# A change to a kernel

A Trainium2 kernel in Tile. Each change is traced through the code before it is run; then its result is given, and at the end why.

## The inputs

From the reference program:

~~~python
D_MODEL = 1024
BATCH = 1
SEQ = 1024
DEPTH = 1
DEC_BATCH = 8
DEC_SEQ = 1
PAST_LEN = 1024
PAGE_SIZE = 128
HEAD_DIM = 64
NSA_HEADS = 8
NSA_KV_HEADS = 2
NSA_REP = NSA_HEADS // NSA_KV_HEADS
CMP_LEN = 32
CMP_STRIDE = 16
SEL_LEN = 64
SEL_TOPK = 16
WINDOW = 512
Q_BLOCK = 128
ROPE_THETA = 10000.0
GDN_HEADS = 4
GDN_DK = 128
GDN_DV = 128
CONV_W = 4
GDN_CHUNK = 64
NSA_Q_W = NSA_HEADS * HEAD_DIM
NSA_KV_W = NSA_KV_HEADS * HEAD_DIM
GDN_QK_W = GDN_HEADS * GDN_DK
GDN_V_W = GDN_HEADS * GDN_DV
GDN_CONV_CH = 2 * GDN_QK_W + GDN_V_W
MIX_W = NSA_Q_W + GDN_V_W
IN_W = NSA_Q_W + 6 * NSA_KV_W + 3 * NSA_HEADS + GDN_CONV_CH + GDN_V_W + 2 * GDN_HEADS
_FF_RAW = -(-8 * D_MODEL // 3)
D_FF = -(-_FF_RAW // 256) * 256
NEG = -1e30
SEL_BONUS = 1e4
EPS = 1e-6
kernel_name = 'hybrid_nsa_gdn_decode_step'
F32 = jnp.float32
_drawn_inputs = setup_inputs
def setup_inputs(seed: int = 0) -> dict:
    key = jax.random.key(seed)
    ks = jax.random.split(key, 20)
    n_pages = PAST_LEN // PAGE_SIZE
    n_pool = DEC_BATCH * n_pages * 5 // 4
    w_buf = min(WINDOW, PAST_LEN)
    G, dh = NSA_KV_HEADS, HEAD_DIM
    nrm = jax.random.normal
    page_table = jax.random.permutation(ks[0], n_pool)[:DEC_BATCH * n_pages].reshape(DEC_BATCH, n_pages).astype(jnp.int32)
    return {
        'x_prompt': nrm(ks[1], (BATCH, SEQ, D_MODEL), F32),
        'x_sample': nrm(ks[2], (DEC_BATCH, DEC_SEQ, D_MODEL), F32),
        'cache_nsa_kv': nrm(ks[3], (DEPTH, n_pool, PAGE_SIZE, 4, G, dh), F32),
        'cache_nsa_win': nrm(ks[4], (DEPTH, DEC_BATCH, w_buf, 2, G, dh), F32),
        'state_gdn_S': 0.1 * nrm(ks[5], (DEPTH, DEC_BATCH, GDN_HEADS, GDN_DK, GDN_DV), F32),
        'state_gdn_conv': nrm(ks[6], (DEPTH, DEC_BATCH, CONV_W - 1, GDN_CONV_CH), F32),
        'page_table': page_table,
        'norm_mix': 1.0 + 0.02 * nrm(ks[7], (DEPTH, D_MODEL), F32),
        'w_in': nrm(ks[8], (DEPTH, D_MODEL, IN_W), F32) * D_MODEL ** -0.5,
        'nsa_cmp_pe': 0.1 * nrm(ks[9], (DEPTH, 2, CMP_LEN, dh), F32),
        'nsa_cmp_w': nrm(ks[10], (DEPTH, 2, CMP_LEN, dh, dh), F32) * (CMP_LEN * dh) ** -0.5,
        'gdn_conv_w': 0.5 * nrm(ks[11], (DEPTH, CONV_W, GDN_CONV_CH), F32),
        'gdn_a_log': jnp.log(jax.random.uniform(ks[12], (DEPTH, GDN_HEADS), F32, 1.0, 16.0)),
        'gdn_dt_bias': jnp.log(jnp.expm1(jax.random.uniform(ks[13], (DEPTH, GDN_HEADS), F32, 0.001, 0.1))),
        'gdn_norm': 1.0 + 0.02 * nrm(ks[14], (DEPTH, GDN_DV), F32),
        'w_out': nrm(ks[15], (DEPTH, MIX_W, D_MODEL), F32) * MIX_W ** -0.5,
        'norm_ffn': 1.0 + 0.02 * nrm(ks[16], (DEPTH, D_MODEL), F32),
        'w_gate_up': nrm(ks[17], (DEPTH, D_MODEL, 2 * D_FF), F32) * D_MODEL ** -0.5,
        'w_down': nrm(ks[18], (DEPTH, D_FF, D_MODEL), F32) * D_FF ** -0.5,
        'norm_final': 1.0 + 0.02 * nrm(ks[19], (D_MODEL,), F32),
    }
def setup_inputs(seed=0):
    import zlib
    import numpy as np
    out = dict(_drawn_inputs(seed))
    spreads = {}
    factors = {'gdn_norm': 6.652, 'norm_ffn': 4.133, 'norm_final': 2.824}
    for name, (base, spread) in spreads.items():
        noise = np.random.default_rng([zlib.crc32(name.encode()), seed]).standard_normal(out[name].shape)
        drawn = base * np.exp(spread * noise) if base else spread * noise
        out[name] = __import__('jax').numpy.asarray(drawn.astype(out[name].dtype))
    for name, factor in factors.items():
        out[name] = (out[name] * factor).astype(out[name].dtype)
    return out
~~~

## The kernel

This version passes the check below. Parts that the changes do not touch are left out, as marked.

~~~python
from contextlib import ExitStack
from itertools import chain
import numpy as np
import concourse.bass as bass
import concourse.tile as tile
from concourse import mybir
from concourse._compat import with_exitstack
F32 = mybir.dt.float32
F32R = mybir.dt.float32r
BF = mybir.dt.bfloat16
I32 = mybir.dt.int32
AF = mybir.ActivationFunctionType
OP = mybir.AluOpType
AX = mybir.AxisListType
D = 1024
T = 1024
NB = 8
NT = T + NB
CH = 344
FF = 2816
EPS = 1e-6
NEG = -1e30
PSUM = bass.MemoryType.PSUM
DRAM = bass.MemoryType.DRAM
ID, ONE, UIN, GSM, C2S, SEL, IDX, GE = 0, 128, 256, 384, 512, 528, 544, 560
BM, SB, MD, MW, MC, CW = 561, 565, 568, 696, 824, 1336
def _constants():
# ... lines 28 to 44 left out
    for b in range(8):
        end = np.arange(64)[None, :] * 16 + 31
        c[:, MC + 64 * b:MC + 64 * b + 64] = np.where(end > 128 * b + i[:, None], NEG, 0.0)
    inv = (10000.0 ** (-np.arange(32) * 2.0 / 64)).astype(np.float32)
    pos = np.minimum(np.arange(NT), T).astype(np.float32)
    ang = (pos[:, None] * inv[None, :]).astype(np.float64)
    co, si = np.cos(ang).astype(np.float32), np.sin(ang).astype(np.float32)
    rope = np.concatenate([co, co, si, -si], axis=1)
# ... lines 53 to 60 stand in the diff
    ld, send = nc.sync.dma_start, nc.sync.dma_start
    y_p, y_s, kv_p, win_p, S_p, conv_p, kv_s, win_s, S_s, conv_s = O
    xp = A['x_prompt'][0]
    xs = A['x_sample'].rearrange("b t d -> (b t) d")
    w_in = A['w_in'][0]
# ... lines 66 to 70 left out
    def pool(name, bufs=1, side="left", space=None):
        kw = {"space": space} if space is not None else {"side": side}
        return tc.tile_pool(name=name, bufs=bufs, reuse_waits="tile", **kw)
    dram = ctx.enter_context(tc.tile_pool(name="dram", bufs=1, space=DRAM))
    con = ctx.enter_context(pool("con"))
    q_scr = dram.tile([T, 512], F32, name="q_scr")
    w_scr = dram.tile([512, 256], F32, name="w_scr")
    c_scr = dram.tile([12, 128, T], F32, name="c_scr")
    z_scr = dram.tile([4, 128, T], F32, name="z_scr")
    u_scr = dram.tile([128, 32, 128], F32, name="u_scr")
    k_scr = dram.tile([8, 128, 2560], F32, name="k_scr")
    x_scr = dram.tile([2, 128, 32, 32], F32, name="x_scr")
# ... lines 83 to 90 stand in the diff
        tag = ALIAS.get(tag, tag) if tag not in ps_bufs else tag
        if tag == "g":
            return psg.tile([128, 512], F32, name="g", bufs=2)
        return ps_now[0].tile([128, 512], F32, name=tag, bufs=ps_bufs[tag])
    def psum_phase(p, **bufs):
        ps_now[0] = p
        ps_bufs.clear()
        ps_bufs.update(bufs)
    def schedule(*streams):
        clock = 0.0
        live = [[0.0, None, g] for g in streams]
        while live:
# ... lines 103 to 106 left out
            step = next(x[2], live)
# ... lines 108 to 114 left out
    def split(h, l, src):
        S.copy(h, src)
        V.tensor_tensor(l, src, h.bitcast(F32), op=OP.subtract)
    class Stores(list):
        def __init__(self, dma=None):
            self.dma = dma or send
        def flush(self):
            while self:
                self.dma(*self.pop(0))
        def put(self, dst, src):
            self.append((dst, src))
# ... lines 126 to 144 left out
    be = mp.tile([128, 9, 4], F32, name="be")
# ... lines 146 to 158 left out
        for _ in range(3):
# ... lines 160 to 166 left out
        S.activation(e, e, AF.Exp, scale=-1.0)
        s1, z2, r1 = (pool.tile(shape, F32, name=n) for n in ("sp1", "sp2", "spr"))
        V.tensor_scalar(s1, e, 2.0, None, op0=OP.add)
        V.reciprocal(s1, s1)
        V.tensor_tensor(s1, s1, e, op=OP.mult)
        V.tensor_tensor(z2, s1, s1, op=OP.mult)
# ... lines 173 to 175 left out
        V.scalar_tensor_tensor(r1, r1, 1.0, s1, op0=OP.add, op1=OP.mult)
        V.tensor_scalar(e, x, 0.0, None, op0=OP.max)
        V.scalar_tensor_tensor(r1, r1, 2.0, e, op0=OP.mult, op1=OP.add)
# ... lines 179 to 194 left out
        last = pc.tile([128, 12, 11], F32, name="last", bufs=1)
# ... lines 196 to 230 left out
        wh = pc.tile([128, 8, 128], F32R, name="ch_h")
        wl = pc.tile([128, 8, 128], F32R, name="ch_l")
        raw = pc.tile([128, 8, 128], F32, name="ch_raw")
        ld(raw, w_in[:, col:col + 128].rearrange("(k p) c -> p k c", p=128))
        S.copy(wh, raw)
        G.tensor_tensor(wl, raw, wh.bitcast(F32), op=OP.subtract)
# ... lines 237 to 245 left out
        p1 = left.enter_context(pool("p1", 1, "right"))
# ... lines 247 to 281 left out
        anchor, raws = [None], []
# ... lines 283 to 285 left out
                raw = raws[-1].tile([128, 352], F32, name="wraw", bufs=8 if len(raws) == 1 else 5)
# ... lines 287 to 290 left out
                h = pw.tile([128, 352], F32R, name="wh", bufs=10)
                l = pw.tile([128, 352], F32R, name="wl", bufs=10)
# ... lines 293 to 378 left out
        first = ExitStack()
# ... lines 380 to 439 left out
        V.tensor_scalar(be, be, 1.0, None, op0=OP.add)
# ... lines 441 to 451 left out
        V.tensor_tensor(kgs, pt, gc, op=OP.subtract)
# ... lines 453 to 455 left out
    HB = [128, 4, 128]
    def sumsq(gw, pv, tag):
        sq = gw.tile(HB, F32, name="sq", bufs=1)
        S.activation(sq, pv, AF.Square)
        ss = gw.tile([128, 4], F32, name=tag + "ss")
        V.tensor_reduce(out=ss, in_=sq, op=OP.add, axis=AX.X)
        V.tensor_scalar(ss, ss, EPS, None, op0=OP.add)
# ... lines 463 to 480 left out
        G.affine_select(out=dc, in_=dc, compare_op=OP.is_ge, fill=0.0, base=0,
                        pattern=[[0, 4], [1, 128]], channel_multiplier=-1)
# ... lines 483 to 499 left out
        X = gw.tile([128, 32, 32], F32, name="X", bufs=1)
# ... lines 501 to 534 left out
            def both(lhs, rhs, then):
                for n in range(2):
                    p = four(lambda o, h: mm(o, lhsT=lhs[n][:, h], rhs=rhs[n][:, h], start=True, stop=True))
                    then(n, p)
# ... lines 539 to 543 left out
            Y, XTn, Xn, Z = tiles("Y"), tiles("XTn"), tiles("Xn"), tiles("Z")
# ... lines 545 to 614 left out
        t0 = slice(128 * c, 128 * c + 128)
# ... lines 616 to 621 left out
        ke, kg, kT, aq, qg = (pk[:, n] for n in range(5))
# ... lines 623 to 648 left out
        V.tensor_tensor(aq, p, aq, op=OP.mult)
        G.tensor_tensor(qg, q_, qg, op=OP.mult)
# ... lines 651 to 657 left out
        t0 = slice(128 * c, 128 * c + 128)
        p = four(outp, "tp")
        sq = gw.tile(HB, F32, name="sq", bufs=1)
        S.activation(sq, p, AF.Square)
        os_ = gw.tile([128, 4], F32, name="oss")
        V.tensor_reduce(out=os_, in_=sq, op=OP.add, axis=AX.X)
# ... lines 664 to 678 left out
        for src in range(2):
# ... lines 680 to 689 left out
        for src in range(2):
# ... lines 691 to 703 left out
        for src in range(2):
# ... lines 705 to 745 left out
    def mixers(tail):
        with pool("mid") as mid, pool("psb", space=PSUM) as ps:
            psum_phase(ps, S=3, X=2, O=1)
            rest = front()
            ckt_, cvn_, gsc_ = (mid.tile(sh, F32, name=n) for sh, n in
                                (([128, 9, 64], "ckt"), ([64, 9, 128], "cvn"), ([128, 8, 24], "gsc")))
            V.memset(ckt_[:, :, 63], 0.0)
            sv.update(ckt=ckt_, cvn=cvn_, gsc=gsc_)
            cw, cst = compress_setup(mid)
            def attention_main():
                yield lambda: "gdn" in start and "nat2" in start
                with pool("at", 2) as at:
                    with pool("ac", 1) as tmp:
                        yield from compress_prompt(tmp, cw, cst)
                    with pool("as", 1) as tmp:
                        for g in range(2):
                            start["stack", g] = yield from attention_stacks(at, tmp, g)
                    yield lambda: "nat" in start
                    start.update(free=1)
                    with pool("aq", 2) as aq, pool("aw", 2) as aw:
                        start.update(aq=aq, aw=aw)
                        yield lambda: done["P"] == 17
            start, done = {}, dict(Q=0, A=0, F=0, C=0, P=0, W=0)
# ... lines 769 to 775 stand in the diff
            neg = lg.tile([128, 8, 24], F32, name="neg")
            V.tensor_scalar(neg, gab[:, :8, :24], -1.0, None, op0=OP.mult)
            V.tensor_copy(sv['gsc'].rearrange("p i (g b h) -> p i g h b", g=2, b=3),
                          softplus(lg, neg, [128, 8, 24]).rearrange("p i (g h b) -> p i g h b", g=2, b=3))
        yield from gdn_prepare(start)
        yield from gdn_scan(start)
        start.update(gdn=1)
        yield lambda: "free" in start and done["C"] >= 1
        yield from sample_gdn()
        yield from sample_attention(cw, cst)
        hT = start["hT"] = residual_tiles(tail.enter_context(pool("ht", 1, "right")))
        rn = start["rn"] = tail.enter_context(pool("rn", 1, "right")).tile([128, 9], F32, name="rn")
        with pool("rs", 1, "right") as op:
# ... lines 789 to 799 stand in the diff
            yield lambda: "aq" in start and done["A"] >= u - 1 and done["C"] >= u - 3
            q = load_queries(start["aq"], g, i)
# ... lines 802 to 871 left out
        t0 = slice(128 * i, 128 * i + 128)
        qn = aw.tile([128, 4, 64], F32, name="qn")
# ... lines 874 to 877 left out
        qt = aw.tile([128, 512], F32R, name="qt_a", bufs=3)
        qo = aw.tile([128, 512], F32R, name="qo", bufs=3)
# ... lines 880 to 889 left out
        w0 = 128 * max(0, i - 4)
        return 128 * (i + 1), w0, 128 * (i + 1) - w0
    def score_maxima(aw, st, q, g, i):
        nk, w0, nw_ = window(i)
        md, mw, mc = maskb[:, 0:128], maskb[:, 128:256], maskb[:, 256 + 64 * i:320 + 64 * i]
        qt, qo = q
# ... lines 896 to 952 left out
        V.tensor_tensor(sm, sm, pw.bitcast(F32), op=OP.mult)
        s1, t1, z2, r1 = (aw.tile(sh, F32, name=n) for n in ("s1", "t1", "z2", "r1"))
        V.tensor_scalar(s1, sm, 1.0, None, op0=OP.add)
# ... lines 956 to 958 left out
        V.tensor_tensor(z2, t1, t1, op=OP.mult)
# ... lines 960 to 966 left out
        V.scalar_tensor_tensor(r1, r1, 1.0, t1, op0=OP.add, op1=OP.mult)
# ... lines 968 to 981 left out
        nk, w0, nw_ = window(i)
        md, mw, mc = maskb[:, 0:128], maskb[:, 128:256], maskb[:, 256 + 64 * i:320 + 64 * i]
        qt, qo = q
# ... lines 985 to 988 left out
        O = bank("O")
# ... lines 990 to 993 left out
        late = []
# ... lines 995 to 1016 left out
        t0 = slice(128 * i, 128 * i + 128)
# ... lines 1018 to 1036 left out
        sq = gw.tile([128, 64], F32, name="sg_sq", bufs=1)
        csf = cs[:, 0:8].rearrange("p m b -> p (m b)")
        V.tensor_tensor(sq, csf, csf, op=OP.mult)
# ... lines 1040 to 1050 left out
        V.tensor_tensor(qk, q_, k_, op=OP.mult)
# ... lines 1052 to 1078 left out
        V.tensor_tensor(vn, vn, bt, op=OP.mult)
        V.tensor_tensor(o, pv[:, :, 0], eg, op=OP.mult)
        V.tensor_tensor(qk, qk, vn, op=OP.mult)
        V.tensor_tensor(o, o, qk, op=OP.add)
# ... lines 1083 to 1097 left out
        sq = gw.tile([128, 32], F32, name="sg_sq2", bufs=1)
        of = o.rearrange("p h b -> p (h b)")
        V.tensor_tensor(sq, of, of, op=OP.mult)
# ... lines 1101 to 1105 left out
        V.tensor_tensor(of, of, ro, op=OP.mult)
        S.activation(zs, zs, AF.Silu)
        V.scalar_tensor_tensor(o, o, nw, zs, op0=OP.mult, op1=OP.mult)
# ... lines 1109 to 1116 left out
        G.iota(io, pattern=[[0, 1]], base=0, channel_multiplier=1)
# ... lines 1118 to 1141 left out
        V.tensor_scalar(gt, gt, 1.0, None, op0=OP.add)
# ... lines 1143 to 1162 left out
                ks = sw.tile([128, 1024], F32, name="ks", bufs=4)
# ... lines 1164 to 1191 left out
                kw = sw.tile([128, 512], F32, name="kw", bufs=4)
# ... lines 1193 to 1310 left out
    CUTS = ((0, 384), (384, 384), (768, 264))
# ... lines 1312 to 1315 left out
        at.tiles, at.pool = H, hp
        return at
    def residual(op, hT):
        for t in range(9):
# ... lines 1320 to 1324 left out
            for k4 in range(2):
                p = bank("g")
                pv = p.rearrange("p (k t) -> p k t", k=4)
                for k in range(4):
                    kk = 4 * k4 + k
# ... lines 1330 to 1349 stand in the diff
            out.append((k, h, l))
        return out
# ... lines 1352 to 1358 stand in the diff
        keep = Stores()
        for m in range(8):
            wh, wl = w.pop(0)
            p = bank("g")
            for i, (k, mh, ml) in enumerate(mix):
                for j, (x, y) in enumerate(((wh, mh), (wh, ml), (wl, mh))):
                    mm(p[:, :n], lhsT=x[:, k], rhs=y[:, :n], start=i == 0 and j == 0, stop=i == 7 and j == 2)
                if i % 2 and i < 7:
                    yield 0.96, OGAP
            V.tensor_tensor(hT(m, t0), hT(m, t0), p[:, :n], op=OP.add)
# ... lines 1369 to 1377 stand in the diff
        a0, n0 = CUTS[c]
# ... lines 1379 to 1388 stand in the diff
        v = op.tile([128, 3], F32, name="vo", bufs=1)
        V.memset(v, 1.0)
# ... lines 1391 to 1411 stand in the diff
        def parts(n, src):
            t = B[n]
            for k in (slice(0, 2), slice(2, 4)):
                S.copy(t[0][:, k], src[:, k])
                (G if k.start else V).tensor_tensor(t[1][:, k], src[:, k], t[0][:, k].bitcast(F32), op=OP.subtract)
                yield
        def sub(out, x, y):
# ... lines 1419 to 1434 stand in the diff
    W_GU = A['w_gate_up'][0]
    count = {"raw": 0, "si": 0}
    def ring(gw, kind, first, shape, dtype=F32):
        n = count[kind]
        count[kind] += 1
        return gw.tile(shape, dtype, name=f"q{first + n % 3}")
    def gu_raw(gw, k2, cols, slot=None):
        raw = gw.tile([128, 4, 256], F32, name=f"q{slot}") if slot else ring(gw, "raw", 7, [128, 4, 256])
        n = 256 // len(cols)
        for x, o in enumerate(cols):
            i = ld(raw[:, :, n * x:n * x + n], W_GU[512 * k2:512 * k2 + 512, o:o + n].rearrange("(k p) c -> p k c", p=128))
        return raw, i
    def wsplit(dst, src, eng=None):
# ... lines 1448 to 1479 stand in the diff
        for k2 in range(2):
            raw, i = gu_raw(gw, k2, (o,))
            r.append(raw)
        if u % 2 and u // 2 < NB:
            with tc.issue_after(i.ins):
                ld(win_s[u // 2, 0:511], win_c[u // 2, 1:512])
        return r
    WS, WL = (V, V), (V, G)
    def both(x, y):
        for _ in zip(x, y):
            yield
        yield from y
    def run(plan, n):
        for x in range(n):
# ... lines 1494 to 1524 stand in the diff
            tag, b = ORDER[n]
            new = (tag, q) not in banks
            if new:
                banks[tag, q] = bank(tag)
            p = banks[tag, q][:, :258]
            bh, bl = B[b]
            for k in range(nk):
                c = slice(128 * k, 128 * k + 128)
                for j, (x, y) in enumerate(((0, bh), (0, bl), (1, bh))):
                    mm(p, lhsT=w[n][:, x, c], rhs=y[:, k, 258 * q:258 * q + 258], start=new and k == 0 and j == 0,
                       stop=k == nk - 1 and j == 2, skip_group_check=True)
            yield q, n, p
            next(prep, None)
    SERIAL = [(q, n) for q in range(2) for n in range(7)]
    PAIRED = [(q, n) for n in range(7) for q in range(2)]
# ... lines 1540 to 1587 left out
    def combo(pools, b, x, shape, dtype=F32R):
        name = SLOT[b]
        return pools[name[0] == "T"].tile(shape, dtype, name=name + "hl"[x])
    def group_raw(gw, g):
        r = [gw.tile([128, NT], F32, name=f"q{x}") for x in range(4)]
        for x in range(4):
            ld(r[x], g_scr[1 + 4 * g + x])
        return r
    POOLED = ()
    def group_build(pools, r, g, C, spare=None):
        n1, n2 = slice(0, HN), slice(HN, NT)
        plan = {}
        def loc(x, t):
            return [r[x + k][:, t] for k in range(2)]
        b11, b12, b21, b22 = loc(0, n1), loc(0, n2), loc(2, n1), loc(2, n2)
        def part(step, b, src):
            def hi():
                c = combo(pools, b, g % 2, [128, 2, 2, HN])
                C[b] = c[:, 0], c[:, 1]
                for k in range(2):
                    S.copy(c[:, 0, k], src[k])
            def lo():
                for k in range(2):
                    (G if k and b in POOLED and g else V).tensor_tensor(
                        C[b][1][:, k], src[k], C[b][0][:, k].bitcast(F32), op=OP.subtract)
            plan.setdefault(step, []).append(hi)
            plan.setdefault(step + (1 if spare is not None else 3), []).append(lo)
        def sub(step, o, a, b, eng=G):
            def f():
                for k in range(2):
                    eng.tensor_tensor(o[k], a[k], b[k], op=OP.subtract)
            plan.setdefault(step, []).append(f)
        if spare is not None:
# ... lines 1621 to 1625 left out
            sub(8, b11, b22, t1, V)
            part(9, "T2", b11)
            part(10, (1, 0), b21)
            sub(11, b21, b21, b11)
            part(11, "T1", t1)
# ... lines 1631 to 1648 stand in the diff
        g, m = v // 4, v % 4
        ld(raw, A['w_down'][0, 128 + 512 * g:640 + 512 * g, 256 * m:256 * m + 256].rearrange("(k p) c -> p k c", p=128))
# ... lines 1651 to 1666 stand in the diff
        ld(gf, _ap(A['norm_final'], 0, [[0, 128], [1, D]]))
        for x, j in enumerate((0, 21)):
            for dst, b, src in ((gs, ((0, 0), "T3")[x], g_scr[j]),
                                (wd, ("T2", (1, 0))[x], A['w_down'][0, 128 * j:128 * j + 128])):
                n = src.shape[-1]
                raw = gw.tile([128, n], F32, name=f"q{2 * x + (dst is wd)}")
                ld(raw, src)
                t = combo(pools, b, 1, [128, 2, n])
                S.copy(t[:, 0], raw)
                G.tensor_tensor(t[:, 1], raw, t[:, 0].bitcast(F32), op=OP.subtract)
                dst.append((t[:, 0], t[:, 1]))
                yield
        yield gs, wd, gf
    def last_down(fw, pools, acc, gs, wd, gf):
        for t in (8, 0, 1, 2, 3, 4, 5, 6, 7):
            c0 = 128 * t if t < 8 else NT - 128
            y = combo(pools, ("T4", (1, 1))[t % 2], 1, [128, D], F32)
            p = ps_now[0].tile([128, 1024], F32, name="Y", bufs=3)
# ... lines 1685 to 1695 left out
            V.tensor_scalar(ss, ss, 1.0 / D, EPS, op0=OP.mult, op1=OP.add)
            rs = rsqrt(fw, ss, [128, 1], "y")
            V.scalar_tensor_tensor(y, p, rs, gf, op0=OP.mult, op1=OP.mult)
            if t < 8:
                ld(y_p[0, c0:c0 + 128], y)
# ... lines 1701 to 1743 stand in the diff
            keep = Stores()
            raws = pair_raw(gw, 1)
            C = [{} for _ in range(5)]
            for u in range(20):
                if u < 19:
                    w_next, a = unit_weights(gw, hT.pool, u + 1, raws)
                    prep = pair_weights(w_next, *a)
                    if u < 18:
                        raws = pair_raw(gw, u + 2)
                else:
# ... lines 1754 to 1757 left out
                    prep = both(pair_weights(w_next, *a[0]), group_build(pools, gr, 0, C[0], spare))
                if u % 2 == 0:
                    sis = gate_pair(gw, B, w, prep)
                else:
                    up_pair(tw, B, w, prep, sis, 1 + u // 2 * 2, keep)
                for _ in prep:
# ... lines 1764 to 1802 stand in the diff
            last_down(gw, pools, acc, *[x for x in last if x][0])
_INS = ['x_prompt', 'x_sample', 'cache_nsa_kv', 'cache_nsa_win', 'state_gdn_S', 'state_gdn_conv', 'page_table',
        'norm_mix', 'w_in', 'nsa_cmp_pe', 'nsa_cmp_w', 'gdn_conv_w', 'gdn_a_log', 'gdn_dt_bias', 'gdn_norm',
        'w_out', 'norm_ffn', 'w_gate_up', 'w_down', 'norm_final']
_OUTS = [(1, 1024, 1024), (8, 1, 1024), (1, 1, 1024, 4, 2, 64), (1, 1, 512, 2, 2, 64), (1, 1, 4, 128, 128),
         (1, 1, 3, 1536), (1, 8, 1, 4, 2, 64), (1, 8, 512, 2, 2, 64), (1, 8, 4, 128, 128), (1, 8, 3, 1536)]
def kernel(**inputs):
# ... lines 1810 to 1812 left out
    arrays, args = {}, {}
# ... lines 1814 to 1816 left out
    for name, a in data.items():
        arrays[f"in_{name}_dram"] = a
        args[name] = nc.dram_tensor(f"in_{name}_dram", a.shape, mybir.dt.from_np(a.dtype), kind="ExternalInput").ap()
# ... lines 1820 to 1824 left out
~~~

## The check

Each version is built for the chip and then run in the instruction-level simulator with its race detector on. The run must end, and the outputs must be finite and agree with the reference within bounds. A version can fail by a data race, a semaphore race, a deadlock, NaN or inf, wrong values, a read of memory that it has not written, or a refusal by the build. The simulator fills memory that was never written with NaN and refuses most reads of bytes that still belong to an earlier tile. Tile gives a tile its slot at its first write; tiles of one tag take their slots in the order in which the code first writes them, while other ready work may be reordered; a deadlock over slots is found when the kernel is built.

## Change 1, to the kernel above

~~~diff
--- before.py
+++ after.py
@@ -53,8 +53,18 @@
     return c, rope
 def _ap(a, off, pat):
     return bass.AP(tensor=a.tensor, offset=a.offset + off, ap=[list(p) for p in pat])
+class InOrder:
+    def __init__(self, tc, engine):
+        self.tc, self.engine = tc, engine
+    def __getattr__(self, name):
+        op = getattr(self.engine, name)
+        def issue(*args, **kw):
+            i = op(*args, **kw)
+            self.tc.keep_in_program_order(i)
+            return i
+        return issue
 @with_exitstack
-def hybrid_step(ctx, tc, A, O, phases=9, mix=None):
+def hybrid_step(ctx, tc, A, O):
     nc = tc.nc
     mm, tr = nc.tensor.matmul, nc.tensor.transpose
     V, S, G = nc.vector, nc.scalar, nc.gpsimd
@@ -83,8 +93,9 @@
     x2_scr = dram.tile([8, 128, 4, 128], F32, name="x2_scr")
     h_scr = dram.tile([8, 128, NT], F32, name="h_scr")
     g_scr = dram.tile([22, 128, NT], F32, name="g_scr")
-    m_scr = dram.tile([D, NT], F32, name="m_scr") if mix is None else mix
-    psg = ctx.enter_context(tc.tile_pool(name="psg", bufs=2, space=PSUM))
+    m_scr = dram.tile([D, NT], F32, name="m_scr")
+    psg_stack = ctx.enter_context(ExitStack())
+    psg = psg_stack.enter_context(tc.tile_pool(name="psg", bufs=2, space=PSUM))
     ps_now, ps_bufs = [None], {}
     ALIAS = {"mm": "X", "tp": "S", "gd": "g"}
     def bank(tag="mm"):
@@ -769,7 +780,7 @@
             schedule(rest(start), attention_main(), small_streams(cw, cst, start, done, tail), attention_post(start, done),
                      attention_queries(start, done), attention_offsets(start, done), attention_maxima(start, done),
                      attention_values(start, done))
-        return start["hT"], start["rn"], start["oq"], start["op"]
+        return start["hT"], start["rn"], start["oq"], start["op"], start["last"]
     def small_streams(cw, cst, start, done, tail):
         yield lambda: "k" in start
         with pool("lg", 1, "left") as lg:
@@ -789,11 +800,13 @@
             yield from residual(op, hT)
         op = start["op"] = tail.enter_context(ExitStack())
         op = start["oq"] = start["op"].enter_context(pool("oq", 1, "right"))
-        for c in range(3):
+        for c in range(2):
             last = max(u for u, (i, g) in enumerate(UNITS) if i < 3 * c + 3)
             yield from out_proj(op, hT, c, lambda: done["W"] > last)
-            if c < 2:
-                norm_stats(op, hT, rn, c)
+            for _ in norm_stats(op, hT, rn, c):
+                pass
+        start["last"] = ([out_weights(op, m) for m in range(2)], out_mix(op, 2, (4, 5, 6, 7)),
+                         [out_raw(op, m) for m in (2, 3)])
     UNITS = [(i, g) for i in (2,1,0,5,4,3,7,6) for g in range(2)]
     def attention_queries(start, done):
         for u, (i, g) in enumerate(UNITS):
@@ -1330,20 +1343,30 @@
                     tr(pv[:, k, :n].bitcast(F32R), x[:n, 128 * kk:128 * kk + 128], identr[:n, :n])
                 S.copy(hT.tiles[k4][:, :, c0:c0 + n], pv[:, :, :n])
                 yield 0.25, 0.5
-    def out_weights(op, c, m):
-        raw = op.tile([128, 8, 128], F32, name="woraw", bufs=2)
+    def out_raw(op, m, gw=None, slot=None):
+        raw = gw.tile([128, 8, 128], F32, name=f"q{slot}") if slot else op.tile([128, 8, 128], F32, name="woraw", bufs=2)
         ld(raw, A['w_out'][0, :, 128 * m:128 * m + 128].rearrange("(k p) c -> p k c", p=128))
-        wh = op.tile([128, 8, 128], F32R, name="woh", bufs=2)
-        wl = op.tile([128, 8, 128], F32R, name="wol", bufs=2)
+        return raw
+    def out_weights(op, m, raw=None, gw=None, slots=None, eng=None):
+        raw = out_raw(op, m) if raw is None else raw
+        if slots:
+            wh, wl = (gw.tile([128, 8, 128], F32R, name=f"q{x}") for x in slots)
+        else:
+            wh = op.tile([128, 8, 128], F32R, name="woh", bufs=2)
+            wl = op.tile([128, 8, 128], F32R, name="wol", bufs=2)
         S.copy(wh, raw)
-        (G if c < 2 else V).tensor_tensor(wl, raw, wh.bitcast(F32), op=OP.subtract)
+        (eng or G).tensor_tensor(wl, raw, wh.bitcast(F32), op=OP.subtract)
         return wh, wl
+    def mix_raw(op, c, k, name="mraw"):
+        a, n = CUTS[c]
+        raw = op.tile([128, 384], F32, name=name, bufs=2)
+        ld(raw[:, :n], m_scr[128 * k:128 * k + 128, a:a + n])
+        return raw
     def out_mix(op, c, ks):
-        a, n = CUTS[c]
+        n = CUTS[c][1]
         out = []
         for k in ks:
-            raw = op.tile([128, 384], F32, name="mraw", bufs=2)
-            ld(raw[:, :n], m_scr[128 * k:128 * k + 128, a:a + n])
+            raw = mix_raw(op, c, k)
             h = op.tile([128, 384], F32R, name="mh", bufs=8)
             l = op.tile([128, 384], F32R, name="ml", bufs=8)
             split(h[:, :n], l[:, :n], raw[:, :n])
@@ -1352,7 +1375,7 @@
     def out_proj(op, hT, c, ready):
         a, n = CUTS[c]
         t0 = slice(a, a + n)
-        w = [out_weights(op, c, m) for m in range(2)]
+        w = [out_weights(op, m) for m in range(2)]
         mix = out_mix(op, c, (4, 5, 6, 7))
         yield ready
         mix += out_mix(op, c, (0, 1, 2, 3))
@@ -1369,9 +1392,14 @@
             keep.flush()
             keep.put(h_scr[m][:, t0], hT(m, t0))
             if m < 6:
-                w.append(out_weights(op, c, m + 2))
+                w.append(out_weights(op, m + 2))
             yield 0.96, OGAP
         keep.flush()
+    def out_part(p, w, mix, ks, n):
+        for i in ks:
+            k, mh, ml = mix[i]
+            for j, (x, y) in enumerate(((0, mh), (0, ml), (1, mh))):
+                mm(p, lhsT=w[x][:, k], rhs=y[:, :n], start=i == 0 and j == 0, stop=i == 7 and j == 2)
     def pieces(c):
         return [(x, a, min(128, CUTS[c][1] - a)) for x, a in enumerate(range(0, CUTS[c][1], 128))]
     def norm_stats(op, hT, r, c):
@@ -1379,10 +1407,16 @@
         t0 = slice(a0, a0 + n0)
         acc = op.tile([128, 384], F32, name="sqo", bufs=2)
         S.activation(acc[:, :n0], hT(0, t0), AF.Square)
-        for m in range(1, 8):
-            sq = op.tile([128, 384], F32, name="mraw", bufs=2)
-            S.activation(sq[:, :n0], hT(m, t0), AF.Square)
-            (V if m % 2 or c == 2 else G).tensor_tensor(acc[:, :n0], acc[:, :n0], sq[:, :n0], op=OP.add)
+        yield
+        sq = []
+        for m in range(1, 9):
+            if m < 8:
+                sq.append(op.tile([128, 384], F32, name="mraw", bufs=2))
+                S.activation(sq[-1][:, :n0], hT(m, t0), AF.Square)
+            if m > 1:
+                (V if m % 2 == 0 or c == 2 else G).tensor_tensor(acc[:, :n0], acc[:, :n0], sq[m - 2][:, :n0], op=OP.add)
+            if m < 8:
+                yield
         p = bank("g")
         for x, a, n in pieces(c):
             mm(p[:n, x:x + 1], lhsT=acc[:, a:a + n], rhs=ones[:, 0:1], start=True, stop=True)
@@ -1391,21 +1425,29 @@
         for x, a, n in pieces(c):
             V.tensor_scalar(v[:n, x:x + 1], p[:n, x:x + 1], 1.0 / D, EPS, op0=OP.mult, op1=OP.add)
         V.tensor_copy(r[:, 3 * c:3 * c + 3], rsqrt(op, v, [128, 3], "f"))
+        yield
     HN = NT // 2
     def norm_ffn(op, hT, r, B, gff, c):
         a0, n0 = CUTS[c]
-        p = ps_now[0].tile([128, 1024], F32, name="Y", bufs=2)
+        p = bank("Y")
         for x, a, n in pieces(c):
             mm(p[:, a:a + n], lhsT=bc(r[:n, 3 * c + x:3 * c + x + 1], 128), rhs=ident[:n, :n], start=True, stop=True)
-        for m in range(8):
-            h = hT(m, slice(a0, a0 + n0))
-            V.scalar_tensor_tensor(h, h, gff[:, m:m + 1], p[:, :n0], op0=OP.mult, op1=OP.mult)
-            for nh in range(2):
-                a, b = max(a0, HN * nh), min(a0 + n0, HN * nh + HN)
-                if a < b:
-                    hi, lo = (t[:, m % 4, a - HN * nh:b - HN * nh] for t in B[m // 4, nh])
-                    S.copy(hi, hT(m, slice(a, b)))
-                    (G if m % 2 else V).tensor_tensor(lo, hT(m, slice(a, b)), hi.bitcast(F32), op=OP.subtract)
+        yield
+        low = []
+        for m in range(9):
+            late, low = low, []
+            if m < 8:
+                h = hT(m, slice(a0, a0 + n0))
+                V.scalar_tensor_tensor(h, h, gff[:, m:m + 1], p[:, :n0], op0=OP.mult, op1=OP.mult)
+                for nh in range(2):
+                    a, b = max(a0, HN * nh), min(a0 + n0, HN * nh + HN)
+                    if a < b:
+                        hi, lo = (t[:, m % 4, a - HN * nh:b - HN * nh] for t in B[m // 4, nh])
+                        S.copy(hi, hT(m, slice(a, b)))
+                        low.append((lo, hT(m, slice(a, b)), hi.bitcast(F32)))
+            for x in late:
+                (V if m % 2 and c == 2 else G).tensor_tensor(*x, op=OP.subtract)
+            yield
     def token_sums(hT, B, hp, tw):
         ha, hb = hT.tiles
         n1, n2 = slice(0, HN), slice(HN, NT)
@@ -1419,16 +1461,17 @@
             V.tensor_tensor(out, x, y, op=OP.subtract)
         for n in ("T3", "T2", "T1"):
             B[n] = [tw.tile([128, 4, HN], F32R, name=n + x) for x in "hl"]
-        sub(ha[:, :, n1], ha[:, :, n2], ha[:, :, n1])
-        yield
-        sub(ha[:, :, n2], hb[:, :, n2], ha[:, :, n2])
-        yield
+        def both(out, x, y):
+            for k in (slice(0, 2), slice(2, 4)):
+                sub(out[:, k], x[:, k], y[:, k])
+                yield
+        yield from both(ha[:, :, n1], ha[:, :, n2], ha[:, :, n1])
+        yield from both(ha[:, :, n2], hb[:, :, n2], ha[:, :, n2])
         yield from parts("T3", ha[:, :, n2])
-        sub(hb[:, :, n2], hb[:, :, n2], ha[:, :, n1])
-        yield
+        yield from both(hb[:, :, n2], hb[:, :, n2], ha[:, :, n1])
         yield from parts("T2", hb[:, :, n2])
         yield from parts("T1", ha[:, :, n1])
-        sub(hb[:, :, n1], hb[:, :, n1], hb[:, :, n2])
+        yield from both(hb[:, :, n1], hb[:, :, n1], hb[:, :, n2])
         yield "end"
         B["T4"] = [hp.tile([128, 4, HN], F32R, name=f"b01{x}") for x in "hl"]
         yield from parts("T4", hb[:, :, n1])
@@ -1448,32 +1491,33 @@
         h, l = (dst[:, x].rearrange("p (k c) -> p k c", c=128) for x in range(2))
         S.copy(h, src)
         (eng or V).tensor_tensor(l, src, h.bitcast(F32), op=OP.subtract)
-    def pair_tiles(gw, ht, u):
+    def pair_tiles(gw, ht, u, slots=range(7)):
         if u % 2 == 0:
-            return [gw.tile([128, 2, 512], F32R, name=f"q{x}") for x in range(7)]
+            return [gw.tile([128, 2, 512], F32R, name=f"q{x}") for x in slots]
         a = ht.tile([128, 4, 2, 512], F32R, name="hTa")
         b = ht.tile([128, 3, 2, 512], F32R, name="hTb")
         return [a[:, x] for x in range(4)] + [b[:, x] for x in range(3)]
-    def plain_weights(gw, j, dst):
-        for k2 in range(2):
-            raw, _ = gu_raw(gw, k2, (128 * j, FF + 128 * j), 7 + k2)
+    def plain_weights(gw, j, dst, slots, eng=None):
+        raws = [gu_raw(gw, k2, (128 * j, FF + 128 * j), slots[k2])[0] for k2 in range(2)]
+        for k2, raw in enumerate(raws):
             for x in range(2):
-                wsplit(dst[2 * x + k2], raw[:, :, 128 * x:128 * x + 128])
-        return dst
+                yield
+                wsplit(dst[2 * x + k2], raw[:, :, 128 * x:128 * x + 128], eng)
     PIECES = ((0, 258), (258, 258), (516, 252), (768, 264))
-    def plain_piece(gw, B, w, si, q):
+    def plain_piece(gw, B, w, si, q, between):
         a, n = PIECES[q]
         nh = a // HN
         t0 = slice(a - HN * nh, a - HN * nh + n)
-        ps = []
         for x in range(2):
             p = bank()
             dense(p[:, :n], lambda k: w[2 * x + k // 4][:, 0, 128 * (k % 4):128 * (k % 4) + 128],
                   lambda k: w[2 * x + k // 4][:, 1, 128 * (k % 4):128 * (k % 4) + 128],
                   lambda k: B[k // 4, nh][0][:, k % 4, t0], lambda k: B[k // 4, nh][1][:, k % 4, t0], 8)
-            ps.append(p)
-        S.activation(si[:, a:a + n], ps[0][:, :n], AF.Silu)
-        V.tensor_tensor(si[:, a:a + n], si[:, a:a + n], ps[1][:, :n], op=OP.mult)
+            if x == 0:
+                S.activation(si[:, a:a + n], p[:, :n], AF.Silu)
+            else:
+                V.tensor_tensor(si[:, a:a + n], si[:, a:a + n], p[:, :n], op=OP.mult)
+            between()
     def pair_raw(gw, u):
         o = FF * (u % 2) + 128 * (1 + 2 * (u // 2))
         r = []
@@ -1494,31 +1538,35 @@
             for f in plan.get(x, ()):
                 f()
             yield
-    def parts(plan, step, dst, src, eng, lag=1):
-        plan.setdefault(step, []).append(lambda: S.copy(dst[0], src))
+    def parts(plan, step, dst, src, eng, lag=2):
+        plan.setdefault(step, []).append(lambda: S.copy(dst()[0], src))
         plan.setdefault(step + lag, []).append(
-            lambda: eng.tensor_tensor(dst[1], src, dst[0].bitcast(F32), op=OP.subtract))
+            lambda: eng.tensor_tensor(dst()[1], src, dst()[0].bitcast(F32), op=OP.subtract))
     def pair_weights(w, a11, a12, a21, a22):
         plan = {}
         def part(step, n, src, eng):
-            parts(plan, step, [w[n][:, x].rearrange("p (k c) -> p k c", c=128) for x in range(2)], src, eng)
+            def dst():
+                return [w[n][:, x].rearrange("p (k c) -> p k c", c=128) for x in range(2)]
+            parts(plan, step, dst, src, eng)
         def add(step, eng, out, x, y, op):
             plan.setdefault(step, []).append(lambda: eng.tensor_tensor(out, x, y, op=op))
         part(0, 0, a11, V)
-        add(1, WS[0], a11, a11, a21, OP.subtract)
-        part(2, 1, a11, V)
-        add(3, WS[1], a11, a22, a11, OP.subtract)
+        add(3, V, a11, a11, a21, OP.subtract)
         part(3, 3, a12, V)
-        part(4, 2, a11, V)
+        part(4, 1, a11, V)
         add(5, G, a21, a21, a22, OP.add)
-        add(6, G, a12, a12, a11, OP.subtract)
-        part(7, 4, a21, V)
-        part(8, 5, a22, WL[0])
-        part(9, 6, a12, WL[1])
-        return run(plan, 14)
+        part(6, 5, a22, V)
+        add(7, V, a11, a22, a11, OP.subtract)
+        part(8, 2, a11, V)
+        add(9, G, a12, a12, a11, OP.subtract)
+        part(9, 4, a21, V)
+        part(12, 6, a12, G)
+        return run(plan, 15)
+    def pair_blocks(raws):
+        return [r[:, :, 128 * x:128 * x + 128] for x in range(2) for r in raws]
     def unit_weights(gw, ht, u, raws):
-        return pair_tiles(gw, ht, u), [r[:, :, 128 * x:128 * x + 128] for x in range(2) for r in raws]
-    ORDER = ("X", (0, 0)), ("V", "T3"), ("X", "T2"), ("g", (1, 0)), ("X", "T1"), ("V", "T4"), ("X", (1, 1))
+        return pair_tiles(gw, ht, u), pair_blocks(raws)
+    ORDER = ("X", (0, 0)), ("V", "T3"), ("X", "T2"), ("Y", (1, 0)), ("X", "T1"), ("V", "T4"), ("X", (1, 1))
     def pair_products(B, w, nk, prep, order):
         banks = {}
         for q, n in order:
@@ -1631,18 +1679,17 @@
             part(12, "T4", b21)
             part(13, (1, 1), b22)
             return run(plan, 15)
-        e = 4
         part(0, (0, 0), b11)
-        sub(e, b11, b12, b11)
-        part(e, (1, 0), b21)
-        sub(2 * e, b12, b22, b12)
-        part(3 * e, "T3", b12)
-        part(3 * e, "T1", b11)
-        sub(4 * e, b12, b22, b11)
-        part(5 * e, "T2", b12)
-        part(6 * e, (1, 1), b22)
-        sub(6 * e, b21, b21, b12)
-        part(7 * e + 2, "T4", b21)
+        part(1, (1, 0), b21)
+        part(2, (1, 1), b22)
+        sub(4, b11, b12, b11)
+        sub(8, b12, b22, b12)
+        sub(12, b22, b22, b11)
+        sub(16, b21, b21, b22)
+        part(14, "T1", b11)
+        part(18, "T3", b12)
+        part(22, "T2", b22)
+        part(28, "T4", b21)
         return run(plan, 36)
     def down_raw(gw, v):
         raw = gw.tile([128, 4, 256], F32, name=f"q{9 - v % 2}")
@@ -1651,16 +1698,31 @@
         return [raw[:, 2 * k:2 * k + 2, 128 * x:128 * x + 128] for x in range(2) for k in range(2)]
     def down_tiles(gw, tw, v):
         t = [(tw if x == 13 else gw).tile([128, 2, 2, 256], F32R, name=f"q{x}")
-             for x in ((10, 11, 12, 13) if v % 2 else (4, 5, 6, 7))]
+             for x in ((13, 11, 12, 10) if v % 2 else (4, 5, 6, 7))]
         return [t[n // 2][:, n % 2] for n in range(7)]
     def down_pair(C, w, acc, m, prep, first):
-        for q, n, p in pair_products(C, w, 2, prep, PAIRED):
+        banks = {}
+        for n, (tag, b) in enumerate(ORDER):
+            new = tag not in banks
+            if new:
+                banks[tag] = ps_now[0].tile([128, 2, 512], F32, name="Z", bufs=4)
+            p = banks[tag][:, :, :258]
+            bh, bl = C[b]
+            for q in range(2):
+                for k in range(2):
+                    c = slice(128 * k, 128 * k + 128)
+                    for j, (x, y) in enumerate(((0, bh), (0, bl), (1, bh))):
+                        mm(p[:, q], lhsT=w[n][:, x, c], rhs=y[:, k, 258 * q:258 * q + 258],
+                           start=new and k == 0 and j == 0, stop=k == 1 and j == 2, skip_group_check=True)
+                if not q:
+                    next(prep, None)
             m1, h = ((0, 0), (1, 1), (1, 0), (0, 0), (1, 1), (1, 0), (0, 1))[n]
-            a = acc(m + m1, slice(HN * h + 258 * q, HN * h + 258 * q + 258))
+            a = acc(m + m1, slice(HN * h, HN * h + HN)).rearrange("p (q n) -> p q n", q=2)
             if first and n in (0, 1, 2, 6):
                 S.copy(a, p)
             else:
                 V.tensor_tensor(a, a, p, op=OP.add)
+            next(prep, None)
     def last_weights(gw, pools):
         gs, wd = [], []
         gf = combo(pools, "T1", 1, [128, D], F32)
@@ -1701,43 +1763,118 @@
             else:
                 ld(y_s[:, 0], y[120:128])
     tail = ExitStack()
-    hT, rn, oq, op_stack = mixers(tail)
+    hT, rn, oq, op_stack, last_out = mixers(tail)
     mix_stack.close()
+    RES = {(0, 1): 0, (1, 1): 1, (2, 1): 3, (3, 0): 2}
+    RES_OF = (0, 1, 3, 2)
     with tail, pool("hn") as hp, pool("gw") as gw:
         gff = gw.tile([128, 8], F32, name="gff")
         ld(gff, _ap(A['norm_ffn'], 0, [[1, 128], [128, 8]]))
         B = {(k, n): [hp.tile([128, 4, HN], F32R, name=f"b{k}{n}{x}") for x in "hl"] for k in range(2) for n in range(2)}
         with pool("psc", space=PSUM) as ps:
-            psum_phase(ps, mm=2)
-            for c in range(2):
-                norm_ffn(oq, hT, rn, B, gff, c)
-            w0 = plain_weights(gw, 0, [gw.tile([128, 2, 512], F32R, name=f"q{x}") for x in range(4)])
+            psum_phase(ps, mm=4, Y=2)
+            S, V, G = InOrder(tc, S), InOrder(tc, V), InOrder(tc, G)
+            op = oq
+            wo, mix, wraw = last_out
+            wraw.append(out_raw(op, 4, gw, 12))
+            w0 = [gw.tile([128, 2, 512], F32R, name=f"q{x}") for x in range(4)]
+            p0 = plain_weights(gw, 0, w0, (8, 7))
+            next(p0)
+            n2 = CUTS[2][1]
+            cut = slice(CUTS[2][0], NT)
+            norm = [norm_ffn(op, hT, rn, B, gff, c) for c in range(3)]
+            raws = [mix_raw(op, 2, k, ("mraw", "sqo")[k // 2]) for k in range(4)]
+            next(norm[0])
+            banks = []
+            NE = 5
+            for m in range(NE):
+                if m > 1:
+                    wo.append(out_weights(op, m, wraw[m - 2], gw, ((4, 5), (6, 9), (10, 11))[m - 2], (V, G)[m % 2]))
+                banks.append(bank("g" if m % 3 == 2 else "mm")[:, :n2])
+                out_part(banks[m], wo[m], mix, range(4), n2)
+            def mixes(ks):
+                for k in ks:
+                    h = op.tile([128, 384], F32R, name="mh", bufs=8)
+                    l = op.tile([128, 384], F32R, name="ml", bufs=8)
+                    split(h[:, :n2], l[:, :n2], raws[k][:, :n2])
+                    mix.append((k, h, l))
+            for x in range(3):
+                next(norm[0])
+            mixes((0, 1))
+            next(norm[0])
+            mixes((2, 3))
+            for _ in norm[0]:
+                pass
+            next(norm[1])
+            stats = norm_stats(op, hT, rn, 2)
+            keep = Stores()
+            for m in range(8):
+                if m >= NE:
+                    banks.append(bank("g" if m % 3 == 2 else "mm")[:, :n2])
+                out_part(banks[m], wo[m], mix, range(4, 8) if m < NE else range(8), n2)
+                V.tensor_tensor(hT(m, cut), hT(m, cut), banks[m], op=OP.add)
+                keep.flush()
+                keep.put(h_scr[m][:, cut], hT(m, cut))
+                next(stats)
+                if m < 2:
+                    wo.append(out_weights(op, m + 5, eng=(V, G)[m]))
+                elif m == 2:
+                    wo.append(out_weights(op, 7, None, gw, (4, 5), G))
+                next(norm[1], None)
+                if m > 2:
+                    next(p0, None)
+            keep.flush()
+            for x in norm[0], norm[1], p0:
+                for _ in x:
+                    pass
             s0, s1 = (ring(gw, "si", 10, [128, NT]) for _ in range(2))
-            plain_piece(gw, B, w0, s0, 0)
-            w1 = plain_weights(gw, 21, [gw.tile([128, 2, 512], F32R, name=f"q{x}") for x in (4, 5, 6, 9)])
-            plain_piece(gw, B, w0, s0, 1)
-            norm_stats(oq, hT, rn, 2)
-            norm_ffn(oq, hT, rn, B, gff, 2)
-            op_stack.close()
-            tw = tail.enter_context(pool("tw", 1, "right"))
-            sums = token_sums(hT, B, hp, tw)
-            plain_piece(gw, B, w1, s1, 0)
-            plain_piece(gw, B, w1, s1, 1)
-            next(sums)
-            next(sums)
-            for x in (2, 3):
-                for w, si in ((w0, s0), (w1, s1)):
-                    plain_piece(gw, B, w, si, x)
-                    for _ in range(3):
-                        if next(sums, "end") == "end":
-                            break
+            w1 = [gw.tile([128, 2, 512], F32R, name=f"q{x}") for x in (4, 5, 6, 9)]
+            p1 = plain_weights(gw, 21, w1, (7, 8))
+            todo, pools = [], [hp]
+            def last_norm():
+                next(stats)
+                yield
+                yield from p1
+                next(norm[2])
+                yield
+                yield from norm[2]
+                op_stack.close()
+                pools.append(tail.enter_context(pool("tw", 1, "right")))
+                todo.append(token_sums(hT, B, hp, pools[1]))
+            early = last_norm()
+            def before():
+                for _ in range(3):
+                    next(early, None)
+            def after():
+                for _ in range(2):
+                    if todo and next(todo[0], "end") == "end":
+                        todo.clear()
+            plain_piece(gw, B, w0, s0, 0, lambda: next(early))
+            plain_piece(gw, B, w0, s0, 1, before)
+            plain_piece(gw, B, w0, s0, 2, before)
+            for _ in early:
+                pass
+            sums, tw = todo[0], pools[1]
+            for x in range(3):
+                plain_piece(gw, B, w1, s1, x, after)
+            raws = pair_raw(gw, 0)
+            plain_piece(gw, B, w0, s0, 3, after)
+            w, a = pair_tiles(gw, None, 0, range(4)), pair_blocks(raws)
+            first = pair_weights(w, *a)
+            def ahead():
+                for _ in range(3):
+                    next(first)
+                after()
+            plain_piece(gw, B, w1, s1, 3, ahead)
             ld(g_scr[0], s0)
             ld(g_scr[21], s1)
+        psg_stack.close()
         with pool("psd", space=PSUM) as ps:
-            psum_phase(ps, X=4, V=2)
-            pools = (hp, tw)
-            w, a = unit_weights(gw, hT.pool, 0, pair_raw(gw, 0))
-            for _ in pair_weights(w, *a):
+            psum_phase(ps, X=4, V=2, Y=2)
+            for t in 'Y':
+                bank(t)
+            w += pair_tiles(gw, None, 0, range(4, 7))
+            for _ in first:
                 next(sums, None)
             for _ in sums:
                 pass
@@ -1764,39 +1901,41 @@
                     pass
                 w = w_next
             keep.flush()
+        with pool("psf", space=PSUM) as ps:
+            psum_phase(ps)
             acc = residual_tiles(hT.pool)
-            ld(acc.tiles[0][:, 2:4], h_scr[2:4].rearrange("m p n -> p m n"))
-            ld(acc.tiles[1], h_scr[4:8].rearrange("m p n -> p m n"))
-            res = combo(pools, (1, 1), 1, [128, 2, NT], F32)
-            ld(res, h_scr[0:2].rearrange("m p n -> p m n"))
             a = a[1]
             last = []
             for v in range(20):
                 g, i = v // 4, v % 4
-                if i == 0:
-                    if g < 4:
-                        build = group_build(pools, group_raw(gw, g + 1), g + 1, C[g + 1])
-                    else:
-                        build = last_weights(gw, pools)
                 wp = iter(())
                 if v < 19:
                     w_next = down_tiles(gw, tw, v + 1)
                     wp = pair_weights(w_next, *a)
                     if v < 18:
                         a = down_raw(gw, v + 2)
+                if i == 0:
+                    if g < 4:
+                        res = combo(pools, "T4", (g + 1) % 2, [128, 2, NT], F32)
+                        ld(res, h_scr[2 * RES_OF[g]:2 * RES_OF[g] + 2].rearrange("m p n -> p m n"))
+                        build = group_build(pools, group_raw(gw, g + 1), g + 1, C[g + 1])
+                    else:
+                        build = last_weights(gw, pools)
                 def steps():
                     for n in range(14):
                         next(wp, None)
                         if i or n > 11:
                             last.append(next(build, None))
                         yield
-                down_pair(C[g], w, acc, 2 * i, steps(), v == 0)
+                down_pair(C[g], w, acc, 2 * i, steps(), g == 0)
                 for _ in wp:
                     pass
                 if i == 3:
                     last += list(build)
-                if v == 0:
-                    G.tensor_tensor(acc.tiles[0][:, 0:2], acc.tiles[0][:, 0:2], res, op=OP.add)
+                if (g, i) in RES:
+                    for m in range(2):
+                        a_, r_ = acc(2 * RES[g, i] + m, slice(0, NT)), res[:, m]
+                        G.tensor_tensor(a_, a_, r_, op=OP.add)
                 w = w_next
         with pool("pse", space=PSUM) as ps:
             psum_phase(ps)
~~~

### Trace

1. Hunks in order.
 - `InOrder` wraps an engine and calls `keep_in_program_order` on each result; the parameters `phases` and `mix` go.
 - `psg` gets its own `ExitStack`.
 - `mixers` returns a fifth item; `small_streams` runs output projection cuts 0 and 1, and leaves weights 0-1, mix k 4-7 and raws 2-3 for cut 2.
 - `out_raw`, `out_weights`, `mix_raw`, `out_part`: tags woraw, woh, wol, mraw, sqo, and gw tags q4-q6, q9-q12.
 - `token_sums` is cut into halves; `pair_tiles` takes slots; `plain_weights` is a generator; `plain_piece` calls `between`.
 - `parts` takes a lazy `dst` and lag 2; `pair_weights` is reordered; ORDER has "Y" for "g".
 - `group_build` steps are renumbered; q10 and q13 swap in `down_tiles`; `down_pair` uses "Z" [128,2,512].
 - Main: new interleave, pool psf, residual added from `res` per group.

2. PSUM banks. A [128,512] fp32 tile is one 2 KiB bank of eight, by the Trainium skill's PSUM page. psc: mm=4 + Y=2 + psg's 2 = 8. psd: X=4 + V=2 + Y=2 = 8, after `psg_stack.close()`. psf: four Z tiles of two banks = 8. pse: three [128,1024] = 6. Printed code calls `bank("g")` nowhere after the close, since ORDER now names "Y". The stray `bank(t)` for 'Y' is never written and so takes no slot.

3. Cut 2 banks. m=0,1,3,4 take mm (four slots), m=2,5 take g, m=6,7 take mm. m=6 needs m=0's slot, whose `V.tensor_tensor(hT(m, cut), ...)` is written six trips earlier. The bank of `norm_stats` is the third g tile and needs m=2's, read at trip 2. Accumulation: `start=i == 0 and j == 0` comes once in the first half and `stop=i == 7` in the second, each group alone in its bank. `mix` holds k 4,5,6,7 then 0,1,2,3, and the weight is indexed by the k that each entry of `mix` carries, so the sum is whole.

4. Weight slots in cut 2. wo[0], wo[1] hold both woh slots; wo[2..4] take (q4,q5), (q6,q9), (q10,q11). Weight 5 is appended at m=0 after `out_part` of wo[0] has its second half; weight 6 at m=1 likewise; weight 7 takes q4/q5 at m=2 after wo[2]'s last use. Raws: woraw's two slots are read by out_weights 2 and 3 before 5 and 6 load; q12 is read for m=4. wo[5] to wo[7] exist before trips 5 to 7.

5. Can `raws` or `sqo` deadlock under program order? raws 0,1 sit in mraw and 2,3 in sqo. `mixes((0, 1))` and `mixes((2, 3))` are written before `next(stats)` first asks for sqo or mraw. Inside `norm_stats`, the tile at m=3 needs sq[0]'s slot, whose add is written at m=2; the adds cover sq[0] to sq[6].

6. Does `norm_stats(2)` read hT early? Trip m makes next number m+1, which squares hT(m), just after the add into hT(m). The eighth next covers m=7; the ninth, in `last_norm`, does the last add, bank and rsqrt, before `next(norm[2])`. h_scr stores of the cut are flushed before norm[2] overwrites hT, and that read is traced.

7. `early` count. Yields: 1 + 4 (p1) + 1 + 9 = 15. Piece 0 gives 2 nexts, pieces 1 and 2 give 6 each: 14, then the drain ends it, closing `op_stack` and opening tw before `sums, tw = todo[0], pools[1]`. Pieces 0 to 2 cover columns 0-767, normed by cuts 0 and 1. w1 products follow the drain, so p1's splits are all written.

8. Could `token_sums` replace b01 too soon? T4 takes the slot of B (0,1), still read by pieces 2 and 3. The step before it yields "end" as the fifteenth, and `after` then clears `todo`; 20 calls are available, so it stops there. T4 is made only in psd, after every plain piece.

9. Early pair weights. pair_raw(0) uses q7, q8, free since p1 was drained. Tiles q0-q3 replace w0 after `plain_piece(gw, B, w0, s0, 3, after)`. `ahead` runs twice, three steps each: steps 0-5 touch w[0], w[3], w[1] only. w[5] is first asked for at step 6, after `w += pair_tiles(...)` extended the same list, which the lazy `dst()` indexes. This closes.

10. `pair_weights` values. a11-a21 at 3 after w0's low part at 2; w1 at 4 and 6; a22-a11 at 7; w2 at 8 and 10; a12-a11 at 9 after w3's low part at 5; w4 copied at 9 with a21+a22 from 5; w6 at 12 and 14, within run(15). The old values result.

11. `group_build` values. Old T2 was b22-(b12-b11), held in b12; now held in b22, and b21-b22 replaces b21-b12. (1,1) takes the original b22 at 2 and 5, before step 12. T3 reads b12 = b22-b12 from step 8, before step 12 changes b22. T4 low lands at 31 of 36. Equal.

12. `down_pair`. `new` is fixed per n, so both q banks get a start for the first product and none after. X carries n=0,2,4,6, V carries 1,5, Y carries 3: the old sharing. With `first = g == 0`, copies at n=0,1,2,6 cover (0,0),(1,1),(1,0),(0,1), all quarters of each pair, so acc needs no prefill. Z takes three tiles per v over four slots; each is read before the next v asks for it. VectorE takes one PSUM input per add.

13. Residual. RES_OF=(0,1,3,2) loads pairs 0,1,3,2 at g=0..3; RES adds 0 at (0,1), 1 at (1,1), 3 at (2,1), 2 at (3,0), each after that pair's g=0 copy. `res` takes T4 slot (g+1)%2, which build g+1 reclaims at step 28. Steps run: 2 at i=0, 14 at i=1, so step 28 falls at i=2, after the add. The add is on G with SBUF operands only.

14. si slots: s0, s1 take q10, q11, freed by wo[4] at m=4; stores of both are queued before psd. Ring counts are unchanged. Left-out `gate_pair`/`up_pair` lines decide their later stores; nothing printed alters them. Line 1820-24, which calls `hybrid_step`, is left out too; the call signature cannot be checked.

15. Wrapped engines: `(eng or G)` is truthy for an `InOrder`, and closures see the rebound S, V, G. Every slot wait traced above points to an instruction written earlier, so program order adds no cycle there.

16. Weighing: no printed fault. The riskiest access is T4 over b01, closed by `todo.clear()` at "end"; next is `res` in T4's slot, closed by the RES keys. The forecast is a pass, with the unseen call and builder method as residue.

Verdict before the run: it passes the check (chance of passing: 80 in 100).

### Result

The version passed the check.

## Why change 1 passed

A near version deadlocked:

~~~text
DeadlockException: Deadlock detected!
Tile qo_6051 (needed by I-6052, InstMemset from kernel.py::62) is waiting for a slot of tag 'qo' (without tag= or offset=, a tile's tag is its name) of pool 'aq' (bufs=3); all of that tag's slots are held by qo_5826, qo_5841, qo_5926.
Tile qn_7078 (needed by I-7079, InstDMACopy from kernel.py::893) is waiting for a slot of tag 'qn' (without tag= or offset=, a tile's tag is its name) of pool 'aq' (bufs=2); all of that tag's slots are held by qn_6299, qn_6673.
[cut]
~~~

From that version to this one:

~~~diff
--- before.py
+++ after.py
@@ -65,5 +65,5 @@
         return issue
 @with_exitstack
-def hybrid_step(ctx, tc, A, O, phases=9, mix=None):
+def hybrid_step(ctx, tc, A, O):
     nc = tc.nc
     mm, tr = nc.tensor.matmul, nc.tensor.transpose
@@ -94,5 +94,5 @@
     h_scr = dram.tile([8, 128, NT], F32, name="h_scr")
     g_scr = dram.tile([22, 128, NT], F32, name="g_scr")
-    m_scr = dram.tile([D, NT], F32, name="m_scr") if mix is None else mix
+    m_scr = dram.tile([D, NT], F32, name="m_scr")
     psg_stack = ctx.enter_context(ExitStack())
     psg = psg_stack.enter_context(tc.tile_pool(name="psg", bufs=2, space=PSUM))
@@ -765,10 +765,4 @@
             cw, cst = compress_setup(mid)
             def attention_main():
-                nonlocal S, V, G, mm, tr
-                S = InOrder(tc, S)
-                V = InOrder(tc, V)
-                G = InOrder(tc, G)
-                t_ = InOrder(tc, nc.tensor)
-                mm, tr = t_.matmul, t_.transpose
                 yield lambda: "gdn" in start and "nat2" in start
                 with pool("at", 2) as at:
~~~

The easiest place to break was the reach of program order. The passing code writes `S, V, G = InOrder(tc, S), InOrder(tc, V), InOrder(tc, G)` inside the `psc` phase, after `mixers(tail)` has returned. The attention streams are therefore written with unwrapped engines, and the scheduler may still move ready work past an instruction that waits for a slot.

The near version wrapped `S`, `V`, `G`, `mm` and `tr` at the top of `attention_main`. Its build stopped on an `InstMemset` from `kernel.py::62`, which is `i = op(*args, **kw)` inside `issue`, so the blocked memset went through the wrapper. It waits for a fourth `qo` while three are held (`bufs=3`). Likely, the reads that would free one depend on instructions written after the memset on its own engine. The attention lines that would show the exact pair are left out. The `qn` load is a second waiter.

The rule comes from the code and the message: a slot wait kept in program order must be freed only by work that need not follow it.

Inside `psc` that holds for the tiles counted: the banks of m=6 and m=7 wait for adds written at m=0 and m=1, and `mixes` is written before `next(stats)` takes `sqo` and `mraw`. Tile found the near deadlock at build, so no program reached a chip.

The trace in hindsight. Steps 3, 4, 5 and 15 carry the forecast: they count bank and slot waits in the ordered phase and find each freed by earlier-written work. Step 15 does not say that `mixers` runs before the wrapping, which is what the near version violates; that reason is missing.

The counts in steps 7, 8 and 9 hold: 15 yields against 14 calls before the drain, "end" as the fifteenth of `token_sums`, and steps 0 to 5 of `first`.

Step 14 leaves the caller of `hybrid_step` and the left-out `gate_pair` and `up_pair` lines open. The pass settles that the call builds and that program order there makes no cycle in this build. It settles nothing about a chip.

To carry over. When a change forces program order on engines, find exactly which code runs while the wrapper is bound, and check there that each slot wait is freed by work that need not follow the waiting instruction on its engine.
